# A change to a kernel

A Trainium2 kernel in Tile for eight cores. Each change is traced through the code before it is run; then its result is given, and at the end why.

## The inputs

From the reference program:

~~~python
D_MODEL = 2048
BATCH = 1
SEQ = 512
DEPTH = 1
CHUNK = 64
MEM_LEN = 256
H_A = 16
HKV_A = 2
G_A = H_A // HKV_A
HD_A = 64
WINDOW = 128
W_CH = WINDOW // CHUNK
H_B = 16
HD_B = 64
QBLK = 128
H_C = 4
HD_C = 256
NUM_BUCKETS = 32
MAX_DISTANCE = 128
A_Q = H_A * HD_A
A_KV = HKV_A * HD_A
B_W = H_B * HD_B
C_W = H_C * HD_C
N_BRANCH = 3
BRANCH_W = 1024
LN_EPS = 1e-5
SPLIT_SIZES = (A_Q, A_KV, A_KV, A_Q,
               B_W, B_W, B_W, H_B, B_W,
               C_W, C_W,
               N_BRANCH * D_MODEL)
N_IN = sum(SPLIT_SIZES)
kernel_name = "hybrid_swa_sink_fox_memxattn_deepnorm"
_drawn_inputs = setup_float32
def setup_float32(seed: int = 0) -> dict:
    key = jax.random.key(0)
    ks = jax.random.split(key, 16)
    beta = (8.0 * DEPTH) ** -0.25
    f32 = jnp.float32
    x = jax.random.normal(ks[0], (BATCH, SEQ, D_MODEL), f32)
    mem = jax.random.normal(ks[1], (BATCH, MEM_LEN, D_MODEL), f32)
    ln_in_g = 1.0 + 0.02 * jax.random.normal(ks[2], (D_MODEL,), f32)
    ln_in_b = 0.02 * jax.random.normal(ks[3], (D_MODEL,), f32)
    rel_table = 0.5 * jax.random.normal(ks[4], (NUM_BUCKETS, H_A), f32)
    col_scale = jnp.concatenate([
        jnp.ones((A_Q + A_KV,), f32), jnp.full((A_KV,), beta, f32), jnp.ones((A_Q + 2 * B_W,), f32),
        jnp.full((B_W,), beta, f32), jnp.ones((H_B + B_W + 2 * C_W + N_BRANCH * D_MODEL,), f32)])
    w_in = jax.random.normal(ks[5], (DEPTH, D_MODEL, N_IN), f32) * (D_MODEL ** -0.5) * col_scale
    b_gate = 0.02 * jax.random.normal(ks[6], (DEPTH, N_BRANCH, D_MODEL), f32)
    b_forget = jnp.linspace(1.0, 6.0, H_B, dtype=f32)[None, :] + 0.1 * jax.random.normal(ks[7], (DEPTH, H_B), f32)
    sinks = 0.5 * jax.random.normal(ks[8], (DEPTH, H_A), f32)
    mkv_scale = jnp.concatenate([jnp.ones((C_W,), f32), jnp.full((C_W,), beta, f32)])
    w_mem_kv = jax.random.normal(ks[9], (DEPTH, D_MODEL, 2 * C_W), f32) * (D_MODEL ** -0.5) * mkv_scale
    w_branch = jax.random.normal(ks[10], (DEPTH, N_BRANCH, BRANCH_W, D_MODEL), f32) * (BRANCH_W ** -0.5) * beta
    w_out = jax.random.normal(ks[11], (DEPTH, D_MODEL, D_MODEL), f32) * (D_MODEL ** -0.5) * beta
    ln_g = 1.0 + 0.02 * jax.random.normal(ks[12], (DEPTH, D_MODEL), f32)
    ln_b = 0.02 * jax.random.normal(ks[13], (DEPTH, D_MODEL), f32)
    return {"x": x, "mem": mem, "ln_in_g": ln_in_g, "ln_in_b": ln_in_b, "rel_table": rel_table,
            "w_in": w_in, "b_gate": b_gate, "b_forget": b_forget, "sinks": sinks,
            "w_mem_kv": w_mem_kv, "w_branch": w_branch, "w_out": w_out, "ln_g": ln_g, "ln_b": ln_b}
def setup_float32(seed=0):
    import zlib
    import numpy as np
    out = dict(_drawn_inputs(seed))
    spreads = {}
    factors = {'mem': 8.0,
     'ln_in_g': 2.772,
     'ln_in_b': 2.939,
     'rel_table': 8.0,
     'b_gate': 8.0,
     'b_forget': 147.072,
     'sinks': 200.0,
     'w_mem_kv': 8.0,
     'ln_g': 24.551,
     'ln_b': 23.453}
    for name, (base, spread) in spreads.items():
        noise = np.random.default_rng([zlib.crc32(name.encode()), seed]).standard_normal(out[name].shape)
        drawn = base * np.exp(spread * noise) if base else spread * noise
        out[name] = __import__('jax').numpy.asarray(drawn.astype(out[name].dtype))
    for name, factor in factors.items():
        out[name] = (out[name] * factor).astype(out[name].dtype)
    return out
def setup_inputs():
    return {k: jnp.asarray(v).astype(jnp.bfloat16) for k, v in setup_float32(0).items()}
~~~

## The kernel

This version passes the check below. Parts that the changes do not touch are left out, as marked.

~~~python
import ml_dtypes
import numpy as np
from concourse import mybir
import concourse.bass as bass
from concourse.libnrt import PhysicalAddress
from concourse.replica_groups import get_dma_mask_from_physical, logical_to_physical_core_id
BF = mybir.dt.bfloat16
F16 = mybir.dt.float16
F32 = mybir.dt.float32
ACT = mybir.ActivationFunctionType
ALU = mybir.AluOpType
AX = mybir.AxisListType
GROUPS = [list(range(8))]
AQ, AK, AV, AG = 0, 1024, 1152, 1280
BQ, BK, BV, BFO, BG = 2304, 3328, 4352, 5376, 5392
CQ, CG, MG = 6416, 7440, 8464
EPS = 1e-5
NEG = -1e30
ALPHA = 2.0 ** 0.25
_HALF = [15] * 37 + [14] * 27 + [13] * 18 + [12] * 14 + [11] * 9 + [10] * 7 + [9] * 4 + [8] * 4
_BUCKETS = _HALF + [7, 6, 5, 4, 3, 2, 1, 0] + [17, 18, 19, 20, 21, 22, 23] + [24] * 4 + [25] * 4 + [26] * 7 + [27] * 9 + [28] * 14 + [29] * 18
def input_shard_spec():
    return {"x": (None, ("core_a", "core_b", "hbm"), None)}
# ... lines 24 to 33 left out
    selg = [
        ((p[:, None] // 64 == 0) & (p[:, None] % 64 == 32 * g + p[None, :] % 32)).astype(np.float32)
        for g in (0, 1)
    ]
# ... lines 38 to 48 left out
KO = [j + 8 * h + 2 * i for i in range(4) for h in range(2) for j in range(2)]
def _slot(k):
    j = k % 8
    return j // 2, 2 * (j % 2) + k // 8
def _route(logical, node, rank):
    src = logical_to_physical_core_id(logical, node)
    dst = logical_to_physical_core_id(logical - logical % 8 + rank, node)
    pa = PhysicalAddress.from_phys(dst, node_id=node)
    return pa, get_dma_mask_from_physical(src, dst)
class _InOrder:
    def __init__(self, tc, eng):
        self._tc, self._eng = tc, eng
    def __getattr__(self, name):
        f = getattr(self._eng, name)
        def call(*a, **k):
            r = f(*a, **k)
            if r is not None and hasattr(r, "ins"):
                self._tc.keep_in_program_order(r)
            return r
        return call
def kernel(tc, ins, outs):
# ... lines 70 to 73 left out
    wm = ins["w_mem_kv"][0].rearrange("(k p) c -> p k c", p=128)
    wb = ins["w_branch"][0].rearrange("n (k p) c -> p n k c", p=128)
    wo = ins["w_out"][0].rearrange("(k p) c -> p k c", p=128)
# ... lines 77 to 80 left out
    relv_d = nc.dram_tensor("relv", (2, 128, 192), F32)
    pe, ve, ac, po, sp = (_InOrder(tc, e) for e in (nc.tensor, nc.vector, nc.scalar, nc.gpsimd, nc.sync))
    import contextlib
    with contextlib.ExitStack() as es:
        cp = es.enter_context(tc.sbuf_pool(name="const", bufs=1))
# ... lines 86 to 88 left out
        wp = es.enter_context(tc.sbuf_pool(name="wts", bufs=19))
        pacc = es.enter_context(tc.psum_pool(name="pacc", bufs=4))
        psc = es.enter_context(tc.psum_pool(name="psc", bufs=2))
        ptr = es.enter_context(tc.psum_pool(name="ptr", bufs=2))
        def acc(cols=512):
            return pacc.tile([128, cols], F32, tag="acc", name="acc")
        def big(shape, dt, name):
            return m2.tile(shape, dt, tag="t", name=name)
        def mid(shape, dt, name):
            return m1.tile(shape, dt, tag="t", name=name)
        def small(shape, name, dt=F32):
            return cp.tile(shape, dt, name=name)
        xt = big([128, 1024], BF, "xt")
        xsrc = x[:, :].rearrange("t (h c) -> h t c", h=2)
        for h in range(2):
            (sp if h == 0 else ac).dma_start(out=xt[64 * h:64 * h + 64, :], in_=xsrc[h])
        early = cp.tile([128, 272], F32, name="early_s")
        sp.dma_start(out=early[:], in_=early_d[:, :])
        vecs = cp.tile([32, 128], BF, name="vecs")
        ac.dma_start(out=vecs[0:16, :], in_=ins["ln_in_g"].rearrange("(k p) -> k p", p=128))
        ac.dma_start(out=vecs[16:32, :], in_=ins["ln_in_b"].rearrange("(k p) -> k p", p=128))
        pid = nc.sync.partition_id()
        pidv = nc.vector.partition_id()
        pida = nc.scalar.partition_id()
        bgv = cp.tile([6, 128], BF, name="bgv")
        onehb = cp.tile([32, 192], BF, name="onehb")
        snk = cp.tile([128, 2], BF, name="snk")
        bfg = cp.tile([128, 2], BF, name="bfg")
        relt = cp.tile([32, 2], BF, name="relt")
        ac.dma_start(out=onehb[:], in_=oneh_d[:, :])
        with nc.allow_non_contiguous_dma(reason="two table columns"):
            ac.dma_start(out=relt[:], in_=ins["rel_table"][:, bass.ds(pida * 2, 2)])
        for n in range(3):
            ac.dma_start(out=bgv[2 * n:2 * n + 2, :],
                         in_=ins["b_gate"][0, n:n + 1, bass.ds(pida * 256, 256)].rearrange("o (a p) -> (o a) p", p=128))
        def wload(src, off, name):
            t = wp.tile([128, 16, 128], BF, tag="w", name=name)
            sp.dma_start(out=t[:], in_=src[:, :, bass.ds(off, 128)])
            return lambda k: t[:, k, :]
        def wload256(src, off, name):
            ts = []
            for i in range(2):
                t = wp.tile([128, 8, 256], BF, tag="w", name=f"{name}{i}")
                sp.dma_start(out=t[:], in_=src[:, 8 * i:8 * i + 8, bass.ds(off, 256)])
                ts.append(t)
            return lambda k, c: ts[k // 8][:, k % 8, c]
        hd_c = pid // 2
        wmg = {1: wload256(w, pid * 256 + (MG + 2048), "wmg1")}
        t1cols = [(BG, 128, 0), (AG, 128, 128), (BV, 128, 256), (BFO, 2, 384)]
        wt1 = [None] * 4
        for i in (0, 2, 1, 3):
            wt1[i] = wp.tile([128, 4, 386], BF, tag="w", name=f"wt1{i}")
        def t1_load(i, cols):
            for off, wd, o in cols:
                sp.dma_start(out=wt1[i][:, :, o:o + wd], in_=w[:, 4 * i:4 * i + 4, bass.ds(pid * wd + off, wd)])
        with nc.allow_non_contiguous_dma(reason="two forget columns"):
            t1_load(0, t1cols)
        def gate_loads(src, dst):
            ve.tensor_copy(dst, src)
        identf = early[:, 0:128]
        warm = cp.tile([128, 512], BF, name="warm")
        ve.memset(warm[:], 0.0)
        def warmup(n, cols):
            if n:
                ps = acc()
                for i in range(n):
                    pe.matmul(ps[:, 0:cols], warm[:, 0:128], warm[:, 0:cols], start=True, stop=True, skip_group_check=True)
        mhalf = small([128, 1], "mhalf")
        ve.memset(mhalf[:], -0.5)
        akT = cp.tile([128, 576], BF, name="akT")
        ve.memset(akT[:, 0:64], 0.0)
        avs = cp.tile([128, 8, 64], BF, name="avs")
# ... lines 161 to 163 left out
        def rstats(bn, sel, sg, name):
# ... lines 165 to 168 left out
            ps = psc.tile([128, 1 + ns], F32, tag="s", name=name + "ps")
# ... lines 170 to 173 left out
            if ns == 2:
                ve.scalar_tensor_tensor(out=va[:], in0=mr[:, 2:3], scalar=mr[:, 2:3], in1=mr[:, 1:2], op0=ALU.mult, op1=ALU.add)
            else:
                ve.tensor_tensor(out=mr[:, 2:], in0=mr[:, 2:], in1=mr[:, 2:], op=ALU.mult)
                ve.tensor_reduce(out=va[:], in_=mr[:, 1:], op=ALU.add, axis=AX.X)
            r = small([128, 1], name + "rs")
            po.tensor_tensor(out=r[:], in0=va[:], in1=mhalf[:], op=ALU.pow)
            return mr[:, 0:1], r
        lxbn = small([128, 2, 6], "lxbn")
        for i in range(2):
            ve.bn_stats(out=lxbn[:, i, :], in_=xt[:, i * 512:(i + 1) * 512])
        warmup(8, 512)
        xmean, xr = rstats(lxbn, early[:, 128:256], sgn[:, 0:1], "lx")
        identb = cp.tile([128, 128], BF, name="identb")
        ve.tensor_copy(identb[:], identf)
        identh = cp.tile([128, 128], F16, name="identh")
        ve.tensor_copy(identh[:], identf)
        pv = ptr.tile([128, 32], BF, tag="t", name="pv")
        pe.transpose(pv[:], vecs[:], identb[0:32, 0:32])
        gb = cp.tile([128, 32], F32, name="gb")
        ac.copy(gb[:], pv[:])
        pb_ = ptr.tile([128, 6], BF, tag="t", name="pbg")
        pe.transpose(pb_[:], bgv[:], identb[0:6, 0:6])
        bgate = small([128, 6], "bgate")
        ac.mul(bgate[:], pb_[:], 0.5)
        warmup(8, 128)
        xn = big([128, 1024], F16, "xn")
        hT = [cp.tile([128, 4, 8, 64], F16, name=f"hT{i}") for i in range(4)]
        hown = [cp.tile([128, 4, 64], F16, name=f"hsb{i}") for i in range(4)]
        pxt = []
        for i in range(4):
            pool, tag = ((psc, "s"), (ptr, "t"), (pacc, "acc"), (pacc, "acc"))[i]
            pxt.append([pool.tile([128, 2, 64], F16, tag=tag, name="pxt") for j in range(2)])
        def x_norm(i):
            ve.tensor_scalar(out=xn[:, i * 256:(i + 1) * 256], in0=xt[:, i * 256:(i + 1) * 256], scalar1=xmean, scalar2=xr[:], op0=ALU.subtract, op1=ALU.mult)
            for j in range(2):
                pe.transpose(pxt[i][j].rearrange("p a b -> p (a b)"), xn[:, (2 * i + j) * 128:(2 * i + j + 1) * 128], identh[:])
        def x_affine(i):
            for j in range(2):
                for h in range(2):
                    k = 2 * i + j + 8 * h
                    dst, src = hown[i][:, _slot(k)[1], :], pxt[i][j][:, h, :]
                    if j:
                        ac.activation(dst, src, ACT.Identity, scale=gb[:, k:k + 1], bias=gb[:, 16 + k:17 + k])
                    else:
                        ve.tensor_scalar(out=dst, in0=src, scalar1=gb[:, k:k + 1], scalar2=gb[:, 16 + k:17 + k], op0=ALU.mult, op1=ALU.add)
        x_norm(0)
        x_norm(1)
# ... lines 222 to 225 left out
        x_affine(2)
        x_affine(3)
        with tc.collective(replica_groups=GROUPS, shared_outs=[t[:] for t in hT], sems=4) as cc:
            incs = [cc.remote_dma_broadcast_einops(hT[i][:], hown[i][:], remote_sem=cc.sems[i], repeat="R p k f -> S p k R f") for i in range(4)]
            for i in range(4):
                cc.wait_inc(cc.sems[i], incs[i], acquire=[hT[i][:]])
        for h in range(2):
            ps = psc.tile([128, 192], F32, tag="s", name="relps")
            pe.matmul(ps[:], relt[:, h:h + 1].to_broadcast([32, 128]), onehb[:], start=True, stop=True)
            rv = mid([128, 192], F32, "relv")
            ac.copy(rv[:], ps[:])
            ac.dma_start(out=relv_d[h], in_=rv[:])
        warmup(6, 512)
        wbk_t = wp.tile([128, 16, 128], BF, tag="w", name="wbk")
        gate_loads(hown[3][0:1, 0, 0:1], wbk_t[0:1, 0, 0:1])
        sp.dma_start(out=wbk_t[:], in_=w[:, :, bass.ds(pid * 128 + BK, 128)])
        with nc.allow_non_contiguous_dma(reason="two forget columns"):
            for i in (2, 1, 3):
                t1_load(i, t1cols)
        wbq = wload(w, pid * 128 + BQ, "wbq")
        sp.dma_start(out=bfg[:], in_=ins["b_forget"][0:1, bass.ds(pid * 2, 2)].to_broadcast([128, 2]))
        cmask = cp.tile([128, 128], BF, name="cmask")
        sp.dma_start(out=cmask[:], in_=cmask_d[:, :])
        tri = cp.tile([128, 512], F16, name="tri")
        sp.dma_start(out=tri[:], in_=tri_d[:, :])
        memn = wp.tile([128, 2048], BF, tag="w", name="memn")
        sp.dma_start(out=memn[:], in_=mem[bass.ds((pid % 2) * 128, 128), :])
        wmk = wload256(wm, hd_c * 256, "wmk")
        wakv = wload256(w, AK, "wakv")
        waq = wload(w, pid * 128 + AQ, "waq")
        late2 = cp.tile([128, 384], F32, name="late2_s")
        sp.dma_start(out=late2[:], in_=late_d[:, :])
        sp.dma_start(out=snk[:], in_=ins["sinks"][0:1, bass.ds(pid * 2, 2)].to_broadcast([128, 2]))
        bias0 = []
        for h in range(2):
            flat = relv_d[h].rearrange("p c -> (p c)")
            sk = flat[63:63 + 64 * 191].rearrange("(i c) -> i c", c=191)[:, 0:128]
            b0 = cp.tile([128, 128], F32, name=f"bias0{h}")
            sp.dma_start(out=b0[0:64, :], in_=sk)
            sp.dma_start(out=b0[64:128, :], in_=sk)
            bias0.append(b0)
        wmv = wload256(wm, hd_c * 256 + 1024, "wmv")
        rows = {}
        def load_row(nm, src):
            t = cp.tile([128, 512], BF, name=nm)
            for q in range(4):
                sp.dma_start(out=t[32 * q:32 * q + 32, :], in_=src[q * 512:(q + 1) * 512].unsqueeze(0).to_broadcast([32, 512]))
            rows[nm] = t
        def evac(dst, scale=None):
            def f(ps):
                if scale is None:
                    ac.copy(dst, ps[:])
                else:
                    ac.mul(dst, ps[:], scale)
            return f
        def group(ps_ap, lhs, rhs, ks, ps=None, done=None):
            for k in ks:
                pe.matmul(ps_ap, lhs(k), rhs(k), start=k == KO[0], stop=k == KO[15], skip_group_check=True)
                yield 1
            if done:
                done(ps)
        def run(g):
            for _ in g:
                pass
        mkv = cp.tile([128, 512], F16, name="mkv")
        def hmov(k):
            i, sl = _slot(k)
            return hT[i][:, sl, :, :].rearrange("p r f -> p (r f)")
        def hsta(k, t):
            i, sl = _slot(k)
            return hT[i][:, sl, 2 * t:2 * t + 2, :].rearrange("p r f -> p (r f)")
        def ctype(lhs, done):
            ps = acc()
            yield from group(ps[:], lhs, hmov, KO, ps, done)
        thg = cp.tile([128, 6, 512], F16, name="thg")
        def mg_done(i):
            return lambda ps: ac.activation(thg[:, i, :], ps[:], ACT.Tanh, scale=0.5, bias=bgate[:, i:i + 1])
        pmg = [acc() for _ in range(2)]
        for i in range(4):
            for dt in range(2):
                run(group(pmg[dt][:], lambda k: wmg[1](k, slice(dt * 128, dt * 128 + 128)), hmov, KO[4 * i:4 * i + 4]))
        for dt in range(2):
            mg_done(2 + dt)(pmg[dt])
        hTca = ep.tile([128, 4, 4, 256], F16, tag="e", name="hTc")
        hTc = [hTca[:, i] for i in range(4)]
        for i in range(4):
            ve.tensor_copy(hTc[i], hT[i][:].rearrange("p k r f -> p k (r f)")[:, :, bass.ds((pidv % 2) * 256, 256)])
        gate_ab = big([128, 4, 256], BF, "gate_ab")
        bv = cp.tile([128, 4, 128], BF, name="bv")
        zt = small([128, 4, 2], "zt")
        pst = [acc(386) for _ in range(4)]
        bkT = mid([128, 512], BF, "bkT")
        for i in (0, 2, 1, 3):
            if i == 2:
                pbk = psc.tile([128, 512], F32, tag="s", name="pbk")
                run(group(pbk[:], lambda k: wbk_t[:, k, :], hmov, KO))
                ac.copy(bkT[:], pbk[:])
            for t in range(4):
                run(group(pst[t][:], lambda k: hsta(k, t), lambda k: wt1[i][:, k % 4, :], range(4 * i, 4 * i + 4)))
        memT = wp.tile([128, 16, 128], BF, tag="w", name="memT")
        pms = [ptr.tile([128, 8, 128], BF, tag="t", name="pm") for _ in range(2)]
        for k in range(16):
            pe.transpose(pms[k // 8][:, k % 8, :], memn[:, k * 128:(k + 1) * 128], identb[:])
        zmin = small([128, 8], "zmin")
        zf = zt[:].rearrange("p t h -> p (t h)")
        for t in range(4):
# ... lines 332 to 334 left out
            if t == 3:
                ve.tensor_scalar(out=zmin[:], in0=zf, scalar1=-1.0, scalar2=None, op0=ALU.mult)
                ve.tensor_tensor(out=zmin[:], in0=zmin[:], in1=zf, op=ALU.min)
            ve.scalar_tensor_tensor(out=gate_ab[:, t, :], in0=th[:], scalar=1.0, in1=pst[t][:, 0:256], op0=ALU.add, op1=ALU.mult)
            ve.tensor_copy(bv[:, t, :], pst[t][:, 256:384])
        ez = small([128, 8], "ez")
        ac.activation(ez[:], zmin[:], ACT.Exp)
        lz = small([128, 8], "lz")
        ac.activation(lz[:], ez[:], ACT.Ln, bias=1.0)
        nl = small([128, 8], "nl")
        ve.tensor_scalar(out=nl[:], in0=zf, scalar1=0.0, scalar2=-1.0, op0=ALU.min, op1=ALU.mult)
        ve.tensor_tensor(out=nl[:], in0=nl[:], in1=lz[:], op=ALU.add)
        nlh = small([128, 8], "nlh", F16)
        ve.tensor_copy(nlh[:], nl[:])
        for gg in range(2):
            ac.copy(memT[:, gg * 8:gg * 8 + 8, :], pms[gg][:])
        snkf = small([128, 2], "snkf")
        po.tensor_copy(snkf[:], snk[:])
        selg = [late2[:, 0:128], late2[:, 128:256]]
        selq = late2[:, 256:384]
        bqT = mid([128, 512], BF, "bqT")
        run(ctype(wbq, evac(bqT[:], 0.125)))
        wcq = wload256(w, hd_c * 256 + CQ, "wcq")
        wcg = wload256(w, hd_c * 256 + CG, "wcg")
        aqT = mid([128, 512], BF, "aqT")
        mk = cp.tile([128, 2, 2, 128], F16, name="mk")
        mv = cp.tile([128, 2, 256], F16, name="mv")
        cqT = cp.tile([128, 2, 256], F16, name="cqT")
        gate_c = cp.tile([128, 2, 256], BF, name="gate_c")
        def akv():
            ps = acc(256)
            for j in range(8):
                for i in range(2):
                    k = KO[8 * i + j]
                    pe.matmul(ps[64 * i:64 * i + 64, :], hown[_slot(k)[0]][:, _slot(k)[1], :], wakv(k, slice(0, 256)), start=j == 0, stop=j == 7,
                              tile_position=(0, 64 * i), skip_group_check=True)
                yield 0.5
            hi = mid([64, 256], F32, "akhi")
            ac.copy(hi[:], ps[64:128, :])
            mine = mid([64, 256], BF, "akmine")
            ve.tensor_tensor(out=mine[:], in0=ps[0:64, :], in1=hi[:], op=ALU.add)
            every = cp.tile([64, 8, 256], BF, name="akve")
            with tc.collective(replica_groups=GROUPS, shared_outs=[every[:]], sems=1) as cc:
# ... lines 378 to 382 left out
        def akv_pick():
            kv = (pidv // 4) * 64
            akd = big([64, 8, 2, 64], BF, "akd")
            for d in range(2):
                ve.tensor_copy(akd[:, :, d, :], akve[0][:, :, bass.ds(kv, 64)])
            ve.tensor_copy(avs[64:128, :, :], akve[0][:, :, bass.ds(kv + 128, 64)])
            ve.tensor_copy(avs[0:64, 1:8, :], akve[0][:, 0:7, bass.ds(kv + 128, 64)])
            return akd
        def ak_transposes(akd):
            pt = ptr.tile([128, 8, 64], BF, tag="t", name="ptAK")
            for c in range(8):
                pe.transpose(pt[:, c, :], akd[:, c].rearrange("p a b -> p (a b)"), identb[0:64, 0:64])
            ve.tensor_copy(akT[:, 64:576], pt[:].rearrange("p a b -> p (a b)"))
        def mk_gen(t):
            ps = acc(128)
            for k in KO:
                pe.matmul(ps[:], wmk(k, ts[t]), memT[:, k, :], start=k == KO[0], stop=k == KO[15], skip_group_check=True)
                yield 0.25
            ac.copy(mkv[:, t * 128:(t + 1) * 128], ps[:])
        def mv_gen():
            ps = acc(256)
            for k in KO:
                pe.matmul(ps[:], memT[:, k, :], wmv(k, slice(0, 256)), start=k == KO[0], stop=k == KO[15], skip_group_check=True)
                yield 0.5
            ac.copy(mkv[:, 256:512], ps[:])
            every = ep.tile([128, 8, 512], F16, tag="e", name="mkve")
            with tc.collective(replica_groups=GROUPS, shared_outs=[every[:]], sems=1) as cc:
                (recv,) = cc.sems
                inc = cc.remote_dma_broadcast_einops(every[:], mkv[:], remote_sem=recv, repeat="R p f -> S p R f")
                cc.wait_inc(recv, inc, acquire=[every[:]])
            mkve.append(every)
        mkve = []
        def mkv_pick():
            two = mkve[0][:, bass.ds((pidv // 2) * 2, 2), :]
            ve.tensor_copy(mk[:].rearrange("p d r t -> p r d t"), two[:, :, 0:256].rearrange("p r (d t) -> p r d t", d=2))
            ve.tensor_copy(mv[:], two[:, :, 256:512])
        def half(lhs, rhs, done):
            ps = acc(256)
            for k in KO:
                pe.matmul(ps[:], lhs(k), rhs(k), start=k == KO[0], stop=k == KO[15], skip_group_check=True)
                yield 0.5
            done(ps)
        def cgate_done(t):
            def f(ps):
                th = mid([128, 256], F32, "thc")
                ac.activation(th[:], ps[:], ACT.Tanh, scale=0.5)
                ve.scalar_tensor_tensor(out=gate_c[:, t, :], in0=th[:], scalar=1.0, in1=ps[:], op0=ALU.add, op1=ALU.mult)
            return f
        def mg_gen(i):
            n, dt = i // 2, i % 2
            yield from ctype(lambda k: wmg[n](k, slice(dt * 128, dt * 128 + 128)), mg_done(i))
# ... lines 434 to 443 left out
        for t in range(2):
            work.append(("cg", lambda t=t: half(lambda k: hTc[_slot(k)[0]][:, _slot(k)[1], ts[t]], lambda k: wcg(k, slice(0, 256)), cgate_done(t))))
        for i in (0, 1, 4, 5):
            work.append(("mg", lambda i=i: mg_gen(i)))
        cur = [None, None]
        def fill(n):
            while n > 0:
                if cur[0] is None:
                    if not work:
                        return
                    cur[1], make = work.pop(0)
                    cur[0] = make()
                try:
                    n -= next(cur[0])
                except StopIteration:
                    cur[0] = None
        def need(name):
            while (cur[0] is not None and cur[1] == name) or any(w_[0] == name for w_ in work):
                fill(0.5)
        fill(6)
        adds, addm = [], []
        for h in range(2):
            ps = psc.tile([128, 512], F32, tag="s", name="cumps")
            for s in range(4):
                c = 2 * s + h
                pe.matmul(ps[:, s * 128:512], nlh[:, c:c + 1].to_broadcast([128, 128]), tri[:, 0:512 - s * 128],
                          start=s == 0, stop=s == 3, skip_group_check=True)
            a = big([128, 512], F32, f"adds{h}")
            ac.copy(a[:], ps[:])
            adds.append(a)
            d = big([128, 4, 128], F32, f"addm{h}")
            ve.tensor_tensor(out=d[:], in0=ps[:].rearrange("p (a b) -> p a b", a=4), in1=cmask[:].unsqueeze(1).to_broadcast([128, 4, 128]), op=ALU.add)
            addm.append(d)
        wmg[0] = wload256(w, pid * 256 + MG, "wmg0")
        load_row("lig", ins["ln_in_g"])
        load_row("lib", ins["ln_in_b"])
        xqs = []
        for g in range(2):
            xq = mid([128, 512], BF, f"xq{g}")
            for q in range(4):
                sp.dma_start(out=xq[32 * q:32 * q + 32, :], in_=x[32 * g:32 * g + 32, q * 512:(q + 1) * 512])
            xqs.append(xq)
        wmg[2] = wload256(w, pid * 256 + (MG + 2 * 2048), "wmg2")
        load_row("lg", ins["ln_g"][0])
        load_row("lb", ins["ln_b"][0])
        wbr = []
        for n in (1, 0, 2):
            t = wp.tile([128, 8, 256], BF, tag="w", name=f"wbr{n}")
            sp.dma_start(out=t[:], in_=wb[:, n, :, bass.ds(pid * 256, 256)])
            wbr.append(t)
        wbr = [wbr[1], wbr[0], wbr[2]]
        nmax = small([128, 4, 2], "nmax")
        rsum = small([128, 4, 2], "rsum")
        rec = small([128, 4, 2], "rec")
        PB = []
        nm2 = small([128, 4, 2, 2], "nm2")
        for qt in range(4):
            n = (qt + 1) * 128
            pss, sms = [], []
            for h in range(2):
                hs_ = slice(h * 64, h * 64 + 64)
                ps = psc.tile([128, 512], F32, tag="s", name="sB")
                pe.matmul(ps[:, 0:n], bqT[hs_, qt * 128:(qt + 1) * 128], bkT[hs_, 0:n], start=True, stop=True, skip_group_check=True)
                pss.append(ps)
            for h in range(2):
                sm = big([128, 512], F32, f"sm{h}")
                if qt:
                    ve.tensor_tensor_reduce(out=sm[:, 0:n - 128], in0=pss[h][:, 0:n - 128], in1=adds[h][:, 0:n - 128], scale=-1.0, scalar=1e38,
                                            op0=ALU.add, op1=ALU.min, accum_out=nm2[:, qt, h, 0:1])
                ve.tensor_tensor_reduce(out=sm[:, n - 128:n], in0=pss[h][:, n - 128:n], in1=addm[h][:, qt, :], scale=-1.0, scalar=1e38,
                                        op0=ALU.add, op1=ALU.min, accum_out=nm2[:, qt, h, 1:2] if qt else nmax[:, qt, h:h + 1])
                sms.append(sm)
            if qt:
                ve.tensor_tensor(out=nmax[:, qt, :], in0=nm2[:, qt, :, 0], in1=nm2[:, qt, :, 1], op=ALU.min)
            for h in range(2):
                pb = mid([128, 512], BF, f"pb{qt}{h}")
                ac.activation(pb[:, 0:n], sms[h][:, 0:n], ACT.Exp, scale=-1.0, bias=nmax[:, qt, h:h + 1], accum_out=rsum[:, qt, h:h + 1])
                PB.append(pb)
            fill(5)
        oB = psc.tile([128, 4, 2, 64], F32, tag="s", name="oB")
        PTB = {}
        def b_transpose(qt):
            nb = qt + 1
            pt = ptr.tile([128, 2, nb, 128], BF, tag="t", name="ptB")
            for h in range(2):
                for kt in range(nb):
                    pe.transpose(pt[:, h, kt, :], PB[2 * qt + h][:, kt * 128:(kt + 1) * 128], identb[:])
            ptb = big([128, 2, nb, 128], BF, f"ptb{qt}")
            if qt % 2 == 0:
                ve.tensor_copy(ptb[:], pt[:])
            else:
                ac.copy(ptb[:], pt[:])
            PTB[qt] = ptb
        def b_pv(qt):
            for h in range(2):
                for kt in range(qt + 1):
                    pe.matmul(oB[:, qt, h, :], PTB[qt][:, h, kt, :], bv[:, kt, h * 64:h * 64 + 64], start=kt == 0, stop=kt == qt, skip_group_check=True)
        b_transpose(0)
        b_transpose(1)
# ... lines 543 to 552 left out
        ve.tensor_scalar(out=rsum[:], in0=rsum[:], scalar1=2.0, scalar2=None, op0=ALU.mult)
# ... lines 554 to 556 left out
        ve.tensor_tensor(out=tmpB[:], in0=oB[:].rearrange("p a b c -> p (a b) c"),
                         in1=rec[:].rearrange("p a b -> p (a b)").unsqueeze(2).to_broadcast([128, 8, 64]), op=ALU.mult)
        ve.tensor_tensor(out=gB[:], in0=tmpB[:].rearrange("p (a b) c -> p a (b c)", a=4), in1=gate_ab[:, :, 0:128], op=ALU.mult)
        fill(9)
        mines = []
        def gather(src_blocks, name):
            pt = ptr.tile([128, 4, 128], BF, tag="t", name=name + "pt")
            for i, b in enumerate(src_blocks):
                pe.transpose(pt[:, i, :], b, identb[:])
            mine = mid([128, 512], BF, name + "m")
            ve.tensor_copy(mine[:], pt[:].rearrange("p a b -> p (a b)"))
            mines.append(mine)
            every = ep.tile([128, 8, 512], BF, tag="e", name=name + "e")
            with tc.collective(replica_groups=GROUPS, shared_outs=[every[:]], sems=1) as cc:
                (recv,) = cc.sems
                inc = cc.remote_dma_broadcast_einops(every[:], mine[:], remote_sem=recv, repeat="R p f -> S p R f")
                cc.wait_inc(recv, inc, acquire=[every[:]])
            return every
# ... lines 575 to 585 left out
        for h in range(2):
            hs_ = slice(h * 64, h * 64 + 64)
            ps = psc.tile([128, 4, 128], F32, tag="s", name="sA")
# ... lines 589 to 596 left out
        ve.tensor_tensor(out=amx[:], in0=amx[:], in1=snkb, op=ALU.max)
        sd = small([128, 2, 4], "sd")
        ve.tensor_tensor(out=sd[:], in0=snkb, in1=amx[:], op=ALU.subtract)
        ve.tensor_scalar(out=amx[:], in0=amx[:], scalar1=-1.0, scalar2=None, op0=ALU.mult)
# ... lines 601 to 606 left out
        pt = ptr.tile([128, 8, 128], BF, tag="t", name="ptA")
        for h in range(2):
            for t in range(4):
                pe.transpose(pt[:, h * 4 + t, :], pa[:, h, t, :], identb[:])
        pta = big([128, 8, 128], BF, "pta")
        ac.copy(pta[:], pt[:])
        fill(5)
        oA = psc.tile([128, 4, 2, 64], F32, tag="s", name="oA")
        for t in range(4):
            for h in range(2):
                for e in range(2):
                    pe.matmul(oA[e * 64:e * 64 + 64, t, h, :], pta[:, h * 4 + t, e * 64:e * 64 + 64], avs[:, 2 * t + e, :], start=True, stop=True, skip_group_check=True)
        arec = small([128, 4, 2], "arec")
        ve.tensor_tensor(out=asum[:], in0=asum[:], in1=es_[:], op=ALU.add)
        ve.tensor_scalar(out=asum[:], in0=asum[:], scalar1=2.0, scalar2=None, op0=ALU.mult)
        ve.reciprocal(arec[:].rearrange("p t h -> p h t"), asum[:])
        tmpA = big([128, 8, 64], F32, "tmpA")
        gA = mid([128, 4, 128], BF, "gA")
        ve.tensor_tensor(out=tmpA[:], in0=oA[:].rearrange("p a b c -> p (a b) c"),
                         in1=arec[:].rearrange("p a b -> p (a b)").unsqueeze(2).to_broadcast([128, 8, 64]), op=ALU.mult)
        ve.tensor_tensor(out=gA[:], in0=tmpA[:].rearrange("p (a b) c -> p a (b c)", a=4), in1=gate_ab[:, :, 128:256], op=ALU.mult)
        fill(10)
        eA = gather([gA[:, t, :] for t in range(4)], "eA")
        need("cq")
        mkv_pick()
        fill(3)
        cmx = small([128, 2], "cmx")
        csum = small([128, 2], "csum")
        pc = mid([128, 2, 256], BF, "pc")
        ps = psc.tile([128, 2, 256], F32, tag="s", name="sC")
        for t in range(2):
            for d in range(2):
                pe.matmul(ps[:, t, :], cqT[:, d, t * 128:(t + 1) * 128], mk[:, d].rearrange("p r t -> p (r t)"), start=d == 0, stop=d == 1, skip_group_check=True)
        ve.tensor_reduce(out=cmx[:], in_=ps[:], op=ALU.max, axis=AX.X)
        ve.tensor_scalar(out=cmx[:], in0=cmx[:], scalar1=-1.0, scalar2=None, op0=ALU.mult)
        for t in range(2):
            ac.activation(pc[:, t, :], ps[:, t, :], ACT.Exp, bias=cmx[:, t:t + 1], accum_out=csum[:, t:t + 1])
        fill(8)
        pt = ptr.tile([128, 2, 2, 128], BF, tag="t", name="ptC")
        for t in range(2):
            for d in range(2):
                pe.transpose(pt[:, t, d, :], pc[:, t, d * 128:(d + 1) * 128], identb[:])
        ptc = mid([128, 2, 2, 128], BF, "ptc")
        ve.tensor_copy(ptc[:], pt[:])
        need("cg")
        fill(3)
        oC = psc.tile([128, 2, 256], F32, tag="s", name="oC")
        for t in range(2):
            for d in range(2):
                pe.matmul(oC[:, t, :], ptc[:, t, d, :], mv[:, d, :], start=d == 0, stop=d == 1, skip_group_check=True)
        crec = small([128, 2], "crec")
        ve.tensor_scalar(out=csum[:], in0=csum[:], scalar1=2.0, scalar2=None, op0=ALU.mult)
        ve.reciprocal(crec[:], csum[:])
        gC = mid([128, 2, 256], BF, "gC")
        for t in range(2):
            ve.scalar_tensor_tensor(out=gC[:, t, :], in0=oC[:, t, :], scalar=crec[:, t:t + 1], in1=gate_c[:, t, :], op0=ALU.mult, op1=ALU.mult)
        fill(6)
        eC = gather([gC[:, t, d * 128:(d + 1) * 128] for d in range(2) for t in range(2)], "eC")
        wout = []
        for k in range(16):
            t = wp.tile([128, 2048], BF, tag="w", name=f"wout{k}")
            if k == 0:
                gate_loads(mines[-1][0:1, 0:1], t[0:1, 0:1])
            sp.dma_start(out=t[:], in_=wo[:, k, :])
            wout.append(t)
        fill(10)
        mrx = small([128, 2], "mrx")
        ve.tensor_copy(mrx[:, 0:1], xmean)
        ve.tensor_copy(mrx[:, 1:2], xr[:])
        hres = []
        for g in range(2):
            ps = psc.tile([128, 2], F32, tag="s", name="selps")
            pe.matmul(ps[:], selg[g], mrx[:], start=True, stop=True)
            mr = small([128, 2], f"mrg{g}")
            ve.tensor_copy(mr[:], ps[:])
            hr = big([128, 512], F32, f"hres{g}")
            ve.tensor_scalar(out=hr[:], in0=xqs[g][:], scalar1=mr[:, 0:1], scalar2=mr[:, 1:2], op0=ALU.subtract, op1=ALU.mult)
            ve.scalar_tensor_tensor(out=hr[:], in0=hr[:], scalar=ALPHA, in1=rows["lig"][:], op0=ALU.mult, op1=ALU.mult)
            ve.scalar_tensor_tensor(out=hr[:], in0=rows["lib"][:], scalar=ALPHA, in1=hr[:], op0=ALU.mult, op1=ALU.add)
            hres.append(hr)
        evs = []
        for g in range(2):
            ev = ep.tile([128, 8, 512], BF, tag="e", name=f"ev{g}")
            ve.memset(ev[:, 1:8, :], 0.0)
            evs.append(ev)
        need("mg")
        mall = []
        merged = [mid([128, 8, 2, 32], BF, f"mm{g}") for g in range(2)]
        sums = {}
        def branch(g, dt, n):
# ... lines 697 to 699 left out
            for k in range(8):
                if n == 2:
                    c, hd = k // 2, k % 2
                    rhs = e[:, 2 * c:2 * c + 2, hd * 256:(hd + 1) * 256].rearrange("p r (a b) -> p r a b", b=64)[:, :, :, gs]
                else:
                    rhs = e[:, k, :].rearrange("p (a b) -> p a b", b=64)[:, :, gs]
                pe.matmul(ps[:], wbr[n][:, k, dt * 128:dt * 128 + 128], rhs, start=k == 0, stop=k == 7)
            tm = mid([128, 8, 32], F32, f"term{n}")
            ve.scalar_tensor_tensor(out=tm[:], in0=thg[:, 2 * n + dt, :].rearrange("p (a b) -> p a b", b=64)[:, :, gs], scalar=1.0,
                                    in1=ps[:].rearrange("p (a b) -> p a b", b=32), op0=ALU.add, op1=ALU.mult)
            if n == 1:
                sums[g, dt] = tm
            else:
                ve.tensor_tensor(out=merged[g][:, :, dt, :] if n == 2 else sums[g, dt][:], in0=sums[g, dt][:], in1=tm[:], op=ALU.add)
        def exchange(g):
            ma = mid([128, 8, 64], BF, f"mall{g}")
            with tc.collective(replica_groups=GROUPS, shared_outs=[ma[:]], sems=1) as cc:
                (recv,) = cc.sems
                inc = cc.remote_dma_broadcast_einops(ma[:], merged[g][:].rearrange("p s d f -> p s (d f)"), remote_sem=recv, rearrange="R p S f -> S p R f")
                cc.wait_inc(recv, inc, acquire=[ma[:]])
            mall.append(ma)
        for g, dt, n in ((0, 0, 1), (0, 0, 0), (0, 1, 1), (0, 1, 0), (1, 0, 1), (1, 0, 0)):
            branch(g, dt, n)
        for dt in range(2):
            branch(0, dt, 2)
        exchange(0)
        for g, dt, n in ((1, 1, 1), (1, 1, 0), (1, 0, 2), (1, 1, 2)):
            branch(g, dt, n)
        exchange(1)
        accs = []
        def out_mm(g, ks, cols):
            for k in ks:
                R, dt = k // 2, k % 2
                for q in range(4):
                    pe.matmul(accs[g][cols.start // 256][32 * q:32 * q + 32, 0:cols.stop - cols.start], mall[g][:, R, dt * 32:dt * 32 + 32], wout[k][:, q * 512 + cols.start:q * 512 + cols.stop],
                              start=k == 0, stop=k == 15, tile_position=(0, 32 * q), skip_group_check=True)
        def out_y(g, y, bn, i, cols):
            ve.scalar_tensor_tensor(out=y[:, cols], in0=accs[g][cols.start // 256][:, 0:cols.stop - cols.start], scalar=0.5, in1=hres[g][:, cols], op0=ALU.mult, op1=ALU.add)
            ve.bn_stats(out=bn[:, i, :], in_=y[:, cols])
# ... lines 739 to 770 left out
~~~

## The check

Each version is built for the chip and then run in the instruction-level simulator with its race detector on. The run must end, and the outputs must be finite and agree with the reference within bounds. A version can fail by a data race, a semaphore race, a deadlock, NaN or inf, wrong values, a read of memory that it has not written, or a refusal by the build. The simulator fills memory that was never written with NaN and refuses most reads of bytes that still belong to an earlier tile. Tile gives a tile its slot at its first write; tiles of one tag take their slots in the order in which the code first writes them, while other ready work may be reordered; a deadlock over slots is found when the kernel is built.

## Change 1, to the kernel above

~~~diff
--- before.py
+++ after.py
@@ -109,18 +109,12 @@
         ac.dma_start(out=vecs[16:32, :], in_=ins["ln_in_b"].rearrange("(k p) -> k p", p=128))
         pid = nc.sync.partition_id()
         pidv = nc.vector.partition_id()
-        pida = nc.scalar.partition_id()
         bgv = cp.tile([6, 128], BF, name="bgv")
         onehb = cp.tile([32, 192], BF, name="onehb")
         snk = cp.tile([128, 2], BF, name="snk")
         bfg = cp.tile([128, 2], BF, name="bfg")
         relt = cp.tile([32, 2], BF, name="relt")
         ac.dma_start(out=onehb[:], in_=oneh_d[:, :])
-        with nc.allow_non_contiguous_dma(reason="two table columns"):
-            ac.dma_start(out=relt[:], in_=ins["rel_table"][:, bass.ds(pida * 2, 2)])
-        for n in range(3):
-            ac.dma_start(out=bgv[2 * n:2 * n + 2, :],
-                         in_=ins["b_gate"][0, n:n + 1, bass.ds(pida * 256, 256)].rearrange("o (a p) -> (o a) p", p=128))
         def wload(src, off, name):
             t = wp.tile([128, 16, 128], BF, tag="w", name=name)
             sp.dma_start(out=t[:], in_=src[:, :, bass.ds(off, 128)])
@@ -142,7 +136,7 @@
             for off, wd, o in cols:
                 sp.dma_start(out=wt1[i][:, :, o:o + wd], in_=w[:, 4 * i:4 * i + 4, bass.ds(pid * wd + off, wd)])
         with nc.allow_non_contiguous_dma(reason="two forget columns"):
-            t1_load(0, t1cols)
+            t1_load(0, t1cols[:2])
         def gate_loads(src, dst):
             ve.tensor_copy(dst, src)
         identf = early[:, 0:128]
@@ -192,11 +186,7 @@
         pe.transpose(pv[:], vecs[:], identb[0:32, 0:32])
         gb = cp.tile([128, 32], F32, name="gb")
         ac.copy(gb[:], pv[:])
-        pb_ = ptr.tile([128, 6], BF, tag="t", name="pbg")
-        pe.transpose(pb_[:], bgv[:], identb[0:6, 0:6])
-        bgate = small([128, 6], "bgate")
-        ac.mul(bgate[:], pb_[:], 0.5)
-        warmup(8, 128)
+        warmup(12, 128)
         xn = big([128, 1024], F16, "xn")
         hT = [cp.tile([128, 4, 8, 64], F16, name=f"hT{i}") for i in range(4)]
         hown = [cp.tile([128, 4, 64], F16, name=f"hsb{i}") for i in range(4)]
@@ -229,15 +219,16 @@
             incs = [cc.remote_dma_broadcast_einops(hT[i][:], hown[i][:], remote_sem=cc.sems[i], repeat="R p k f -> S p k R f") for i in range(4)]
             for i in range(4):
                 cc.wait_inc(cc.sems[i], incs[i], acquire=[hT[i][:]])
-        for h in range(2):
-            ps = psc.tile([128, 192], F32, tag="s", name="relps")
-            pe.matmul(ps[:], relt[:, h:h + 1].to_broadcast([32, 128]), onehb[:], start=True, stop=True)
-            rv = mid([128, 192], F32, "relv")
-            ac.copy(rv[:], ps[:])
-            ac.dma_start(out=relv_d[h], in_=rv[:])
-        warmup(6, 512)
+        warmup(8, 128)
         wbk_t = wp.tile([128, 16, 128], BF, tag="w", name="wbk")
         gate_loads(hown[3][0:1, 0, 0:1], wbk_t[0:1, 0, 0:1])
+        with nc.allow_non_contiguous_dma(reason="two table columns"):
+            sp.dma_start(out=relt[:], in_=ins["rel_table"][:, bass.ds(pid * 2, 2)])
+        for n in range(3):
+            sp.dma_start(out=bgv[2 * n:2 * n + 2, :],
+                         in_=ins["b_gate"][0, n:n + 1, bass.ds(pid * 256, 256)].rearrange("o (a p) -> (o a) p", p=128))
+        with nc.allow_non_contiguous_dma(reason="two forget columns"):
+            t1_load(0, t1cols[2:])
         sp.dma_start(out=wbk_t[:], in_=w[:, :, bass.ds(pid * 128 + BK, 128)])
         with nc.allow_non_contiguous_dma(reason="two forget columns"):
             for i in (2, 1, 3):
@@ -264,13 +255,21 @@
             sp.dma_start(out=b0[0:64, :], in_=sk)
             sp.dma_start(out=b0[64:128, :], in_=sk)
             bias0.append(b0)
-        wmv = wload256(wm, hd_c * 256 + 1024, "wmv")
         rows = {}
         def load_row(nm, src):
             t = cp.tile([128, 512], BF, name=nm)
             for q in range(4):
                 sp.dma_start(out=t[32 * q:32 * q + 32, :], in_=src[q * 512:(q + 1) * 512].unsqueeze(0).to_broadcast([32, 512]))
             rows[nm] = t
+        load_row("lig", ins["ln_in_g"])
+        load_row("lib", ins["ln_in_b"])
+        xqs = []
+        for g in range(2):
+            xq = mid([128, 512], BF, f"xq{g}")
+            for q in range(4):
+                sp.dma_start(out=xq[32 * q:32 * q + 32, :], in_=x[32 * g:32 * g + 32, q * 512:(q + 1) * 512])
+            xqs.append(xq)
+        wmv = wload256(wm, hd_c * 256 + 1024, "wmv")
         def evac(dst, scale=None):
             def f(ps):
                 if scale is None:
@@ -304,8 +303,18 @@
         for i in range(4):
             for dt in range(2):
                 run(group(pmg[dt][:], lambda k: wmg[1](k, slice(dt * 128, dt * 128 + 128)), hmov, KO[4 * i:4 * i + 4]))
+        pb_ = ptr.tile([128, 6], BF, tag="t", name="pbg")
+        pe.transpose(pb_[:], bgv[:], identb[0:6, 0:6])
+        bgate = small([128, 6], "bgate")
+        ac.mul(bgate[:], pb_[:], 0.5)
         for dt in range(2):
             mg_done(2 + dt)(pmg[dt])
+        for h in range(2):
+            ps = ptr.tile([128, 192], F32, tag="t", name="relps")
+            pe.matmul(ps[:], relt[:, h:h + 1].to_broadcast([32, 128]), onehb[:], start=True, stop=True)
+            rv = mid([128, 192], F32, "relv")
+            ac.copy(rv[:], ps[:])
+            ac.dma_start(out=relv_d[h], in_=rv[:])
         hTca = ep.tile([128, 4, 4, 256], F16, tag="e", name="hTc")
         hTc = [hTca[:, i] for i in range(4)]
         for i in range(4):
@@ -460,7 +469,7 @@
         def need(name):
             while (cur[0] is not None and cur[1] == name) or any(w_[0] == name for w_ in work):
                 fill(0.5)
-        fill(6)
+        fill(3)
         adds, addm = [], []
         for h in range(2):
             ps = psc.tile([128, 512], F32, tag="s", name="cumps")
@@ -475,14 +484,6 @@
             ve.tensor_tensor(out=d[:], in0=ps[:].rearrange("p (a b) -> p a b", a=4), in1=cmask[:].unsqueeze(1).to_broadcast([128, 4, 128]), op=ALU.add)
             addm.append(d)
         wmg[0] = wload256(w, pid * 256 + MG, "wmg0")
-        load_row("lig", ins["ln_in_g"])
-        load_row("lib", ins["ln_in_b"])
-        xqs = []
-        for g in range(2):
-            xq = mid([128, 512], BF, f"xq{g}")
-            for q in range(4):
-                sp.dma_start(out=xq[32 * q:32 * q + 32, :], in_=x[32 * g:32 * g + 32, q * 512:(q + 1) * 512])
-            xqs.append(xq)
         wmg[2] = wload256(w, pid * 256 + (MG + 2 * 2048), "wmg2")
         load_row("lg", ins["ln_g"][0])
         load_row("lb", ins["ln_b"][0])
@@ -492,6 +493,16 @@
             sp.dma_start(out=t[:], in_=wb[:, n, :, bass.ds(pid * 256, 256)])
             wbr.append(t)
         wbr = [wbr[1], wbr[0], wbr[2]]
+        wout = []
+        def release(lo, hi, after=None):
+            for k in range(lo, hi):
+                t = wp.tile([128, 2048], BF, tag="w", name=f"wout{k}")
+                if after is not None and k == lo:
+                    gate_loads(after, t[0:1, 0:1])
+                sp.dma_start(out=t[:], in_=wo[:, k, :])
+                wout.append(t)
+        release(0, 5)
+        fill(6)
         nmax = small([128, 4, 2], "nmax")
         rsum = small([128, 4, 2], "rsum")
         rec = small([128, 4, 2], "rec")
@@ -519,7 +530,7 @@
                 pb = mid([128, 512], BF, f"pb{qt}{h}")
                 ac.activation(pb[:, 0:n], sms[h][:, 0:n], ACT.Exp, scale=-1.0, bias=nmax[:, qt, h:h + 1], accum_out=rsum[:, qt, h:h + 1])
                 PB.append(pb)
-            fill(5)
+            fill(5 if qt < 2 else 6)
         oB = psc.tile([128, 4, 2, 64], F32, tag="s", name="oB")
         PTB = {}
         def b_transpose(qt):
@@ -627,6 +638,21 @@
         ve.tensor_tensor(out=gA[:], in0=tmpA[:].rearrange("p (a b) c -> p a (b c)", a=4), in1=gate_ab[:, :, 128:256], op=ALU.mult)
         fill(10)
         eA = gather([gA[:, t, :] for t in range(4)], "eA")
+        release(5, 7, mines[-1][0:1, 0:1])
+        mrx = small([128, 2], "mrx")
+        ve.tensor_copy(mrx[:, 0:1], xmean)
+        ve.tensor_copy(mrx[:, 1:2], xr[:])
+        hres = []
+        for g in range(2):
+            ps = psc.tile([128, 2], F32, tag="s", name="selps")
+            pe.matmul(ps[:], selg[g], mrx[:], start=True, stop=True)
+            mr = small([128, 2], f"mrg{g}")
+            ve.tensor_copy(mr[:], ps[:])
+            hr = big([128, 512], F32, f"hres{g}")
+            ve.tensor_scalar(out=hr[:], in0=xqs[g][:], scalar1=mr[:, 0:1], scalar2=mr[:, 1:2], op0=ALU.subtract, op1=ALU.mult)
+            ve.scalar_tensor_tensor(out=hr[:], in0=hr[:], scalar=ALPHA, in1=rows["lig"][:], op0=ALU.mult, op1=ALU.mult)
+            ve.scalar_tensor_tensor(out=hr[:], in0=rows["lib"][:], scalar=ALPHA, in1=hr[:], op0=ALU.mult, op1=ALU.add)
+            hres.append(hr)
         need("cq")
         mkv_pick()
         fill(3)
@@ -662,28 +688,8 @@
             ve.scalar_tensor_tensor(out=gC[:, t, :], in0=oC[:, t, :], scalar=crec[:, t:t + 1], in1=gate_c[:, t, :], op0=ALU.mult, op1=ALU.mult)
         fill(6)
         eC = gather([gC[:, t, d * 128:(d + 1) * 128] for d in range(2) for t in range(2)], "eC")
-        wout = []
-        for k in range(16):
-            t = wp.tile([128, 2048], BF, tag="w", name=f"wout{k}")
-            if k == 0:
-                gate_loads(mines[-1][0:1, 0:1], t[0:1, 0:1])
-            sp.dma_start(out=t[:], in_=wo[:, k, :])
-            wout.append(t)
+        release(7, 13, mines[-1][0:1, 0:1])
         fill(10)
-        mrx = small([128, 2], "mrx")
-        ve.tensor_copy(mrx[:, 0:1], xmean)
-        ve.tensor_copy(mrx[:, 1:2], xr[:])
-        hres = []
-        for g in range(2):
-            ps = psc.tile([128, 2], F32, tag="s", name="selps")
-            pe.matmul(ps[:], selg[g], mrx[:], start=True, stop=True)
-            mr = small([128, 2], f"mrg{g}")
-            ve.tensor_copy(mr[:], ps[:])
-            hr = big([128, 512], F32, f"hres{g}")
-            ve.tensor_scalar(out=hr[:], in0=xqs[g][:], scalar1=mr[:, 0:1], scalar2=mr[:, 1:2], op0=ALU.subtract, op1=ALU.mult)
-            ve.scalar_tensor_tensor(out=hr[:], in0=hr[:], scalar=ALPHA, in1=rows["lig"][:], op0=ALU.mult, op1=ALU.mult)
-            ve.scalar_tensor_tensor(out=hr[:], in0=rows["lib"][:], scalar=ALPHA, in1=hr[:], op0=ALU.mult, op1=ALU.add)
-            hres.append(hr)
         evs = []
         for g in range(2):
             ev = ep.tile([128, 8, 512], BF, tag="e", name=f"ev{g}")
@@ -710,6 +716,8 @@
             if n == 1:
                 sums[g, dt] = tm
             else:
+                if g == 0 and n == 2:
+                    release(*((13, 14), (14, 16))[dt], tm[0:1, 0, 0:1])
                 ve.tensor_tensor(out=merged[g][:, :, dt, :] if n == 2 else sums[g, dt][:], in0=sums[g, dt][:], in1=tm[:], op=ALU.add)
         def exchange(g):
             ma = mid([128, 8, 64], BF, f"mall{g}")
~~~

### Trace

1. The diff in order.
- H1: removes `pida` and the `ac` loads of `relt` and `bgv`.
- H2: `t1_load(0, t1cols[:2])` fills columns 0:256 of `wt1[0]` only.
- H3: removes the early `pb_` transpose (ptr, tag "t") and `bgate`; the warmup becomes 12 matmuls.
- H4: removes the `relps` loop (psc, mid "relv", DRAM `relv_d`); adds `relt`, `bgv` and `t1_load(0, t1cols[2:])` on `sp`.
- H5: moves the rows `lig` and `lib` and the two `xq` tiles (mid) ahead of `wmv`.
- H6: puts `pb_`, `bgate` and the `relps` loop (now in ptr) after the `pmg` matmuls.
- H7 to H9: `fill` counts; old row and `xq` block removed; `release` defined, `release(0, 5)`.
- H10: `fill(5 if qt < 2 else 6)`.
- H11: `release(5, 7, ...)` and the `hres` block move to after `eA`.
- H12: `release(7, 13, ...)` replaces the 16 loads.
- H13: `release` of 13, then 14 and 15, inside `branch` for g = 0, n = 2.

2. H1 and H4, operands. `relt` is `[32, 2]` BF, written by `sp.dma_start(out=relt[:], ...bass.ds(pid * 2, 2))`. `bgv` gets rows 0:2, 2:4 and 4:6 at offset `pid * 256`. `pid` is the sync engine's id and these are `sp` DMAs, so the register matches the engine. The readers, `pe.transpose(pb_[:], bgv[:], ...)` and the `relps` matmul, come later in the code. Whether a left-out line still names `pida` cannot be read here.

3. H2 and H4, is `wt1[0]` complete before use? The entries are (BG, 128, 0), (AG, 128, 128), (BV, 128, 256) and (BFO, 2, 384). The first call writes 0:256, the second 256:384 and 384:386. The first reader is `wt1[i][:, k % 4, :]` with i = 0 in the `pst` loop, later in the code than both. All 386 columns are written; this closes.

4. H6, `bgate`. `mg_done` reads `bgate[:, i:i + 1]` when called. The first call is `mg_done(2 + dt)(pmg[dt])`, directly after `ac.mul(bgate[:], pb_[:], 0.5)` on the same engine, with Tile's dependency between them. The ptr tag then sees pbg, relps, relps, pm, pm over two slots. pbg is released by `ac.mul` and each relps by its `ac.copy`; none of these needs a later tile. A relps tile is 192 × 4 = 768 bytes, within one bank. This closes.

5. H6 and `relv_d`. Who writes `relv_d`, and who reads it first? The only printed writer is `ac.dma_start(out=relv_d[h], in_=rv[:])`. In the passing code it stood right after the `hT` collective. The reader is the `bias0` loop: `flat = relv_d[h].rearrange("p c -> (p c)")`, `sk = flat[63:63 + 64 * 191]...`, then `sp.dma_start(out=b0[0:64, :], in_=sk)` and the same for 64:128. That loop is hunk context around `bias0.append(b0)` and stays where it was, after `snk` and before `rows = {}`.

6. Order of the new text: bias0 for h = 0 (reads flat elements 63 to 12286 of `relv_d[0]`), bias0 for h = 1, rows, xq, wmv, the `pmg` matmuls, pbg, and only then the `relps` loop with h = 0 and h = 1 writing `relv_d`. Before the change the write of h = 0 preceded the read of h = 0, so a read-after-write dependency existed. After it, the read is traced first. Could Tile reverse that? Dependencies are recorded instruction by instruction as traced, so the later write can at most get a write-after-read dependency on the read, which fixes the wrong order.

7. Is there another source of the bytes? `relv_d = nc.dram_tensor("relv", (2, 128, 192), F32)` is an internal tensor with no initial contents, and no printed line fills it earlier. The `bias0` DMAs wait for nothing that produces the table. They therefore read memory that was never written, which the simulator holds as NaN. The consumer of `bias0` is in left-out lines of the A scores, but the DMA's read itself is already the fault.

8. H5, mid and big pools. The `xq` tiles now take mid slots before `bkT`, `bqT`, `aqT` and the `relv` pair, and hold them until `hres`. Whether that fits depends on the left-out `m1` depth; no deadlock can be shown or excluded. `hres` takes big slots earlier, with `m2` left out likewise. Its inputs `xmean`, `xr`, `xqs`, `rows` and `selg` are all written before. selps in psc follows oA, whose reader `tmpA` precedes it.

9. H9, wts slots (19). Tiles up to wcg: wmg1 2, wt1 4, wbk 1, wbq 1, memn 1, wmk 2, wakv 2, waq 1, wmv 2, memT 1, wcq 2, wcg 2 = 21. With wmg0, wmg2 and wbr the count is 28. wout4 is number 33 and needs 14 releases. Seventeen tiles come before wcq, and their readers are PE work that needs no wout tile. The printed lines show no cycle here.

10. H11, the gate on `ve`. wout5 is number 34 and needs 15 releases before `ve` can go on; the PE would next stop at selps, which needs `mrx` from `ve`. Printed fills up to there: 3 + 6 + 5 + 5 + 6 + 6 + 9 + 5 + 10 = 55. The generators for akv (4), mk (8), mv (8) and aq (16, if it is a ctype) cost 36 and free the tiles through memT, 17 in all. The order of `work` is partly left out, but `need("cq")` ahead of `mkv_pick` suggests that mk and mv come first. Likely clear.

11. H12 and H13. wout7 is number 36 and needs 17 releases; cq and cg are finished by then, which gives 21. wout12 is number 41 and needs 22, waiting on `sp` for wmg0's readers. wout13 to wout15, numbers 42 to 44, need 23 to 25, and `need("mg")` has retired all 25 before the branches. The gates `tm[0:1, 0, 0:1]` and `t[0:1, 0:1]` are both one element, fp32 to bf16 in SBUF on VectorE. Appends run 0 to 15 in order, and `out_mm` comes afterwards. This closes.

12. Weighing. The wts schedule looks sound, and the mid and big depths stay unknown. The certain fault on every schedule is the one of steps 5 to 7: the `bias0` DMAs read `relv_d` before any instruction has written it. If the simulator let that read through, NaN in the A branch would be the visible symptom, but the unwritten read comes first. Forecast: failure by a read of never-written memory.

Verdict before the run: it reads memory that it has not written, or goes out of bounds (chance of passing: 3 in 100).

### Result

The version produced NaN or inf.

~~~text
concourse.bass_interp.WorkerFailure: Worker process crashed during simulation: 1 (exit code 1), 2 (exit code 1), 3 (exit code 1), 4 (exit code 1), 5 (exit code 1), 6 (exit code 1), 7 (exit code 1), 8 (exit code 1)
Worker 1 raised bass_rust.NonfiniteError: relv has 8192 nan elements, 100%
(The other workers' errors are in this exception's `raised`, and on stderr.)
~~~

## Trying a fix

Steps 5 to 7 found it. The message's `relv` is `relv_d`, and 8192 is 64 × 128, one `sk` read into half of `b0`, all NaN. The `bias0` reads must follow both `relps` writes; moving them there keeps the later `relt` load and matmuls.

~~~diff
--- before.py
+++ after.py
@@ -248,12 +248,4 @@
         sp.dma_start(out=late2[:], in_=late_d[:, :])
         sp.dma_start(out=snk[:], in_=ins["sinks"][0:1, bass.ds(pid * 2, 2)].to_broadcast([128, 2]))
-        bias0 = []
-        for h in range(2):
-            flat = relv_d[h].rearrange("p c -> (p c)")
-            sk = flat[63:63 + 64 * 191].rearrange("(i c) -> i c", c=191)[:, 0:128]
-            b0 = cp.tile([128, 128], F32, name=f"bias0{h}")
-            sp.dma_start(out=b0[0:64, :], in_=sk)
-            sp.dma_start(out=b0[64:128, :], in_=sk)
-            bias0.append(b0)
         rows = {}
         def load_row(nm, src):
@@ -316,4 +308,12 @@
             ac.copy(rv[:], ps[:])
             ac.dma_start(out=relv_d[h], in_=rv[:])
+        bias0 = []
+        for h in range(2):
+            flat = relv_d[h].rearrange("p c -> (p c)")
+            sk = flat[63:63 + 64 * 191].rearrange("(i c) -> i c", c=191)[:, 0:128]
+            b0 = cp.tile([128, 128], F32, name=f"bias0{h}")
+            sp.dma_start(out=b0[0:64, :], in_=sk)
+            sp.dma_start(out=b0[64:128, :], in_=sk)
+            bias0.append(b0)
         hTca = ep.tile([128, 4, 4, 256], F16, tag="e", name="hTc")
         hTc = [hTca[:, i] for i in range(4)]
~~~

Both `relv_d` writes are now traced before the reads, so Tile makes the reads wait. The `sp` queue holds there, but `relt` and all weights for the `pmg` matmuls are loaded earlier, so no cycle forms. No tile or byte is added, and the build already accepted the slots. The A scores read `bias0` later. The remaining risk is a later fault that the early NaN hid, such as a race or a misplaced fill. Chance of passing: 88 in 100.

The patched version passed the check.

The pass confirms that the `bias0` reads needed a traced writer; the patched version was not run on a chip. That the reads "must follow both `relps` writes" is stricter than needed: the load for each h reads only `relv_d[h]` and needs only that write before it. The patch cures the fault and keeps all of change 1. It gives up the tables' early place on `sp`, whose later loads, `wcq` and `wcg` among them, queue behind the wait for `relv_d`, as they did in the kernel before the change. Below the `wcg` load would be another place. That the A scores read `bias0` later rests on left-out lines.

## Why change 1 failed

Dependencies follow the order in which the code records accesses, so a read traced before a write does not wait for that write. The rule comes from how Tile tracks dependencies. Before the change the `relps` loop stood above the `bias0` loop, and that order alone gave each load a write to wait for.

On a chip the same order would load whatever bytes the DRAM tensor held into the bias tables, so the fault is real there and not only the checker's objection (not run).

The trace in hindsight. The forecast named the right fault, but the check lists it as NaN or inf, not as a read of unwritten memory. Steps 5 to 7 decided it.

Step 6 is false in "reads flat elements 63 to 12286": the cut `[:, 0:128]` makes the last element 63 + 63 × 191 + 127 = 12223. Step 12's "If the simulator let that read through, NaN in the A branch would be the visible symptom" was not put to the test: the message reports the NaN in `relv` itself, at the source.

The pass of the patched version settles the question of deadlock in steps 8 to 11, which rested on left-out pool depths and `work` order and on "Likely clear": the moved mid, big and wts tiles build and run. It also settles the doubt over `pida` in step 2.

To carry over. When a block that writes a DRAM scratch tensor is moved later, find every load of that tensor, including unchanged context lines of the diff, and check that each still stands after the write in the code.
